# A change to a kernel

A Trainium2 kernel in Tile. Each change is traced through the code before it is run; then its result is given, and at the end why.

## The inputs

From the reference program:

~~~python
D_MODEL = 1024
BATCH = 1
SEQ = 256
DEPTH = 2
N_RET_HEADS = 4
RET_HEAD_DIM = 128
RET_WIDTH = N_RET_HEADS * RET_HEAD_DIM
POOL_WINDOWS = (2, 4, 8, 16)
POOL_GROUP_DIM = 128
POOL_WIDTH = len(POOL_WINDOWS) * POOL_GROUP_DIM
MIX_WIDTH = RET_WIDTH + POOL_WIDTH
IN_WIDTH = 4 * RET_WIDTH + POOL_WIDTH
CHUNK = 128
ROPE_BASE = 10000.0
CONV_WIDTH = 31
D_FF = -(-8 * D_MODEL // (3 * 256)) * 256
EPS = 1e-6
N_EVEN = (DEPTH + 1) // 2
N_ODD = DEPTH // 2
N_MIXERS = 2
CONV_WIDTH_2 = 3
HEAD_DIM = 64
N_Q_HEADS = D_MODEL // HEAD_DIM
N_KV_HEADS = 4
GROUP = N_Q_HEADS // N_KV_HEADS
WINDOW = 128
BLOCK = 128
D_FF_2 = ((8 * D_MODEL // 3 + 255) // 256) * 256
QKV_WIDTH = (N_Q_HEADS + 2 * N_KV_HEADS) * HEAD_DIM
N_CONV_LAYERS = (DEPTH + 1) // 2
N_ATTN_LAYERS = DEPTH // 2
_drawn_inputs = setup_inputs
def setup_inputs(seed=0):
    out = dict(first_inputs(seed))
    for name, value in second_inputs(seed + 1).items():
        if name != "x":
            out[name + "_2"] = value
    return out
def setup_inputs(seed=0):
    import zlib
    import numpy as np
    out = dict(_drawn_inputs(seed))
    spreads = {}
    factors = {'conv_b_pw1': 7.315,
     'conv_b_dw': 3.604,
     'conv_ln_b': 7.818,
     'conv_b_pw2': 4.713,
     'attn_q_gain_2': 5.508,
     'attn_k_gain_2': 7.588,
     'attn_sinks_2': 74.83}
    for name, (base, spread) in spreads.items():
        noise = np.random.default_rng([zlib.crc32(name.encode()), seed]).standard_normal(out[name].shape)
        drawn = base * np.exp(spread * noise) if base else spread * noise
        out[name] = __import__('jax').numpy.asarray(drawn.astype(out[name].dtype))
    for name, factor in factors.items():
        out[name] = (out[name] * factor).astype(out[name].dtype)
    return out
~~~

## The kernel

This version passes the check below. Parts that the changes do not touch are left out, as marked.

~~~python
import math
from contextlib import ExitStack
import numpy as np
import concourse.bass as bass
import concourse.tile as tile
from concourse import mybir
from concourse._compat import with_exitstack
F32 = mybir.dt.float32
F32R = mybir.dt.float32r
I32 = mybir.dt.int32
AF = mybir.ActivationFunctionType
ALU = mybir.AluOpType
AX = mybir.AxisListType
PSUM = bass.MemoryType.PSUM
P = 128
S = 256
D = 1024
DFF = 2816
NFB = DFF // 256
EPS = 1e-6
NTAP = 31
LAG = 3
AHEAD = 2
RING = 6
STAGE = 2
C_ID = 0
C_DIST = C_ID + 128
C_KDEC = C_DIST + 256
C_HALF = C_KDEC + 4
C_INVF = C_HALF + 16
C_END = C_INVF + 64
R_DMASK = 0
R_QDEC = 512
R_BAND = 1024
R_END = R_BAND + 12 * 128
def shape_constants():
    f = np.float32
    c = np.zeros((P, C_END), f)
    i = np.arange(P)
    c[:, C_ID:C_ID + P] = np.eye(P, dtype=f)
    prev = (P + i[:, None] - i[None, :]).astype(f)
    prev[i[None, :] <= i[:, None]] = 1e30
    own = (i[:, None] - i[None, :]).astype(f)
    own[i[None, :] > i[:, None]] = 1e30
    c[:, C_DIST:C_DIST + P] = prev
    c[:, C_DIST + P:C_DIST + 2 * P] = own
    lg = np.log1p(-(f(2.0) ** (f(-5.0) - np.arange(4, dtype=f)))).astype(f)
    idx = np.arange(P, dtype=f)
    c[:, C_KDEC:C_KDEC + 4] = np.exp(lg[None, :] * (f(127.0) - idx[:, None]))
    c[:, C_HALF:C_HALF + 16] = -0.5
    c[:, C_INVF:C_INVF + 64] = (f(10000.0) ** (-np.arange(64, dtype=f) / f(64)))[None, :]
    r = np.zeros((P, R_END), f)
    rel = idx[None, :] - idx[:, None]
    for h in range(4):
        m = np.where(rel >= 0, np.exp(lg[h] * np.maximum(rel, f(0))), f(0))
        r[:, R_DMASK + h * P:R_DMASK + (h + 1) * P] = m
        r[:, R_QDEC + h * P:R_QDEC + (h + 1) * P] = np.exp(lg[h] * (idx + f(1)))[None, :]
    for g, w in enumerate((2, 4, 8, 16)):
        s, t = i[:, None], i[None, :]
        inw = (s <= t) & (s > t - w)
        cnt = np.minimum(t + 1, w).astype(f)
        eye = np.eye(P, dtype=f)
        first = np.where(inw, f(1) / cnt, f(0)) - eye
        own_b = np.where(inw, f(1) / f(w), f(0)) - eye
        prv = np.where(s > t + P - w, f(1) / f(w), f(0))
        for n, m in enumerate((first, own_b, prv)):
            o = R_BAND + (g * 3 + n) * P
            r[:, o:o + P] = m
    return c, r
@with_exitstack
def block_kernel(ctx: ExitStack, tc: tile.TileContext, A: dict, out: bass.AP):
    nc = tc.nc
    sb = lambda name, bufs=1: ctx.enter_context(tc.tile_pool(name=name, bufs=bufs))
# ... lines 74 to 77 left out
    gpool = sb("gains", 2)
    tmp = sb("tmp", 2)
    acc_p = ctx.enter_context(tc.tile_pool(name="acc", bufs=5, space=PSUM))
    tp_p = ctx.enter_context(tc.tile_pool(name="tp", bufs=3, space=PSUM))
    def acc(name):
        return acc_p.tile([P, 512], F32, tag="acc", name=name)
    def tp(name):
        return tp_p.tile([P, 512], F32, tag="tp", name=name)
    cst = cp.tile([P, C_END], F32, tag="cst", name="cst")
    nc.sync.dma_start(out=cst, in_=A["consts"])
    ident = cst[:, C_ID:C_ID + P]
    h = []
    for hf in range(2):
        t = main.tile([P, D], F32, tag=f"h{hf}", name=f"h{hf}")
        nc.sync.dma_start(out=t, in_=A["x"][hf * P:(hf + 1) * P, :])
        h.append(t)
    def bcast(pool, tag, src, cols, bufs=None):
        kw = {} if bufs is None else {"bufs": bufs}
        t = pool.tile([P, cols], F32, tag=tag, name=tag, **kw)
        nc.scalar.dma_start(out=t, in_=src.partition_broadcast(P))
        return t
    def gain(src):
        return bcast(gpool, "gain", src, D)
    def small(name, cols=4, bufs=4):
        return tmp.tile([P, cols], F32, tag=f"s{cols}_{name}", name=name, bufs=bufs)
    stream = []
    def add_units(name):
        a = A[name]
        n = a.shape[0]
        first = len(stream)
        stream.extend(a[i] for i in range(n))
        return first, n
    loaded = {}
    def load(i):
        st = stg.tile([P, 2048], F32, tag="st", name=f"st{i}")
        nc.sync.dma_start(out=st, in_=stream[i])
        hi = ring.tile([P, 2048], F32R, tag="whi", name=f"whi{i}")
        lo = ring.tile([P, 2048], F32R, tag="wlo", name=f"wlo{i}")
        for c in range(2):
            s = slice(c * 1024, (c + 1) * 1024)
            nc.scalar.activation(out=hi[:, s], in_=st[:, s], func=AF.Copy)
            nc.vector.tensor_tensor(out=lo[:, s], in0=st[:, s], in1=hi[:, s].bitcast(F32), op=ALU.subtract)
        loaded[i] = (hi, lo)
    nload = [0]
    def ensure(i):
        while nload[0] <= min(i, len(stream) - 1):
            load(nload[0])
            nload[0] += 1
    def split(hi, lo, src, scale=None):
        if scale is None:
            nc.scalar.activation(out=hi, in_=src, func=AF.Copy)
            nc.vector.tensor_tensor(out=lo, in0=src, in1=hi.bitcast(F32), op=ALU.subtract)
        else:
            nc.scalar.activation(out=hi, in_=src, func=AF.Copy, scale=scale)
            nc.vector.scalar_tensor_tensor(out=lo, in0=src, scalar=scale, in1=hi.bitcast(F32),
                                           op0=ALU.mult, op1=ALU.subtract)
    def transposes(src, n, name):
        b = tp(name)
        for j in range(n):
            nc.tensor.transpose(out=b[:, j * P:(j + 1) * P], in_=src[:, j * P:(j + 1) * P], identity=ident)
        return b
    def new_xT(hf):
        return [[main.tile([P, 4, P], F32R, tag=f"x{k}{hf}{j}", name=f"x{k}{hf}{j}") for j in range(2)]
                for k in "hl"]
    def xk(x, kt):
        return x[0][kt // 4][:, kt % 4, :], x[1][kt // 4][:, kt % 4, :]
    def rstd_rows(hf):
        junk = tmp.tile([P, D], F32, tag="y", name="junk")
        ss = small("ss", 2)
        for c in range(2):
            s = slice(c * 512, (c + 1) * 512)
            nc.scalar.activation(out=junk[:, s], in_=h[hf][:, s], func=AF.Square, scale=1.0 / 32.0,
                                 accum_out=ss[:, c:c + 1])
        t = small("ms", 1)
        nc.vector.scalar_tensor_tensor(out=t, in0=ss[:, 0:1], scalar=EPS, in1=ss[:, 1:2],
                                       op0=ALU.add, op1=ALU.add)
        r = small("rs", 1)
        nc.gpsimd.tensor_tensor(out=r, in0=t, in1=cst[:, C_HALF:C_HALF + 1], op=ALU.pow)
        return r
    def to_xT(y, x):
        for j in range(2):
            b = transposes(y[:, j * 512:(j + 1) * 512], 4, "ytp")
            b3 = b.rearrange("p (a b) -> p a b", b=P)
            split(x[0][j], x[1][j], b3)
    def norm_to_xT(hf, g):
        r = rstd_rows(hf)
        y = tmp.tile([P, D], F32, tag="y", name="y")
        for c in range(2):
            s = slice(c * 512, (c + 1) * 512)
            nc.vector.scalar_tensor_tensor(out=y[:, s], in0=h[hf][:, s], scalar=r, in1=g[:, s],
                                           op0=ALU.mult, op1=ALU.mult)
        x = new_xT(hf)
        to_xT(y, x)
        return x
    def norm_in_place(hf, g):
        r = rstd_rows(hf)
        for c in range(2):
            s = slice(c * 512, (c + 1) * 512)
            nc.vector.scalar_tensor_tensor(out=h[hf][:, s], in0=h[hf][:, s], scalar=r, in1=g[:, s],
                                           op0=ALU.mult, op1=ALU.mult)
    def mm3(o, xh, xl, wh, wl, start, stop):
        nc.tensor.matmul(o, lhsT=xh, rhs=wh, start=start, stop=False)
        nc.tensor.matmul(o, lhsT=xh, rhs=wl, start=False, stop=False)
        nc.tensor.matmul(o, lhsT=xl, rhs=wh, start=False, stop=stop)
    phases = []
    class Wide:
        def __init__(self, name, get_x, block_done, begin=None, join=False):
            self.join = join
            self.first, self.n = add_units(name)
            self.get_x, self.block_done, self.begin = get_x, block_done, begin
            self.ps = {}
            phases.append(self)
        def step(self, hf, u, hi, lo):
            if u == 0 and self.begin:
                self.begin(hf)
            blk, kh = u // 2, u % 2
            if kh == 0:
                self.ps[hf] = acc(f"w{hf}")
            x = self.get_x(hf)
            o = self.ps[hf]
            for k in range(4):
                xh, xl = xk(x, kh * 4 + k)
                s = slice(k * 512, (k + 1) * 512)
                mm3(o, xh, xl, hi[:, s], lo[:, s], kh == 0 and k == 0, kh == 1 and k == 3)
            if kh == 1:
                self.block_done(hf, blk, o)
    class Out:
        join = False
        def __init__(self, name, get_k, done):
            self.first, self.n = add_units(name)
            self.get_k, self.done = get_k, done
            self.ps = {}
            phases.append(self)
        def step(self, hf, u, hi, lo):
            if u == 0:
                self.ps[hf] = [acc(f"o{hf}{c}") for c in range(2)]
            for k in range(2):
                xh, xl = self.get_k(hf, 2 * u + k)
                st, sp = u == 0 and k == 0, u == self.n - 1 and k == 1
                s = [slice(k * 1024 + c * 512, k * 1024 + (c + 1) * 512) for c in range(2)]
                o = self.ps[hf]
                for c in range(2):
                    nc.tensor.matmul(o[c], lhsT=xh, rhs=hi[:, s[c]], start=st, stop=False)
                    nc.tensor.matmul(o[c], lhsT=xh, rhs=lo[:, s[c]], start=False, stop=False)
                for c in range(2):
                    nc.tensor.matmul(o[c], lhsT=xl, rhs=hi[:, s[c]], start=False, stop=sp)
            if u == self.n - 1:
                self.done(hf, self.ps[hf])
    def residual(hf, ps):
        for c in range(2):
            s = slice(c * 512, (c + 1) * 512)
            nc.vector.tensor_tensor(out=h[hf][:, s], in0=ps[c], in1=h[hf][:, s], op=ALU.add)
    X = {}
    G = {}
    def scoped(name, bufs=1):
        cm = tc.tile_pool(name=name, bufs=bufs, reuse_waits="tile")
        return cm, cm.__enter__()
    state = {"cm": None}
    def open_mix(name):
        if state["cm"] is not None:
            state["cm"].__exit__(None, None, None)
        state["cm"], pool = scoped(name)
        state["pool"] = pool
        return pool
    def ffn(tag, w_gu, w_dn, after):
        act = {}
        def begin(hf):
            if hf == 0:
                open_mix("act" + tag)
        def block_done(hf, blk, o):
            pool = state["pool"]
            sg = tmp.tile([P, 256], F32, tag="sg", name="sg")
            nc.scalar.activation(out=sg, in_=o[:, 0:256], func=AF.Silu)
            gu = tmp.tile([P, 256], F32, tag="gu", name="gu")
            nc.vector.tensor_tensor(out=gu, in0=o[:, 256:512], in1=sg, op=ALU.mult)
            b = transposes(gu, 2, "gutp")
            ah = pool.tile([P, 256], F32R, tag=f"ah{hf}_{blk}", name="ah")
            al = pool.tile([P, 256], F32R, tag=f"al{hf}_{blk}", name="al")
            split(ah, al, b[:, 0:256])
            act[hf, blk] = (ah, al)
        def get_k(hf, kt):
            ah, al = act[hf, kt // 2]
            s = slice((kt % 2) * P, (kt % 2 + 1) * P)
            return ah[:, s], al[:, s]
        Wide(w_gu, lambda hf: X[hf], block_done, begin)
        Out(w_dn, get_k, after)
    def retention_phase():
        R = {}
        def begin(hf):
# ... lines 267 to 270 left out
            rc = pool.tile([P, R_END], F32, tag="rc", name="rc")
            nc.scalar.dma_start(out=rc, in_=A["ret_consts"])
            R["rc"] = rc
            pw = pool.tile([P, 4, P], F32, tag="pw", name="pw")
            nc.scalar.dma_start(out=pw, in_=A["pool_w"])
            R["pw"] = pw
            psc = pool.tile([P, 4], F32, tag="psc", name="psc")
# ... lines 278 to 280 left out
            posi = pool.tile([P, 2], I32, tag="posi", name="posi")
            nc.scalar.dma_start(out=posi, in_=A["positions"])
            posf = pool.tile([P, 2], F32, tag="posf", name="posf")
            nc.vector.tensor_copy(out=posf, in_=posi)
            ang = pool.tile([P, P], F32, tag="ropeA", name="ang")
# ... lines 286 to 288 left out
            kk = pool.tile([P, P], F32, tag="ropeB", name="kk")
# ... lines 290 to 304 left out
            cosd = pool.tile([P, 2, 2, 64], F32, tag="cosd", name="cosd")
            sins = pool.tile([P, 2, 2, 64], F32, tag="sins", name="sins")
# ... lines 307 to 315 left out
        def rope(hf, o, name):
            pool = R["pool"]
            ta = pool.tile([P, 4, 2, 64], F32, tag="ropeA", name="ropeA", bufs=1)
            tb = pool.tile([P, 4, 2, 64], F32, tag="ropeB", name="ropeB", bufs=1)
# ... lines 320 to 325 left out
            r = pool.tile([P, 512], F32, tag="roped", name=name, bufs=2)
# ... lines 327 to 329 left out
        def block_done(hf, blk, o):
            pool = R["pool"]
            t512 = lambda tag, bufs=1: pool.tile([P, 512], F32, tag=tag, name=tag, bufs=bufs)
# ... lines 333 to 358 left out
            elif blk == 2:
# ... lines 360 to 362 left out
                for hh in range(4):
                    s = slice(hh * P, (hh + 1) * P)
                    nc.tensor.matmul(ob[:, s], lhsT=R["sT", hf][:, s], rhs=v[:, s], start=True, stop=hf == 0)
                    if hf == 1:
                        nc.tensor.matmul(ob[:, s], lhsT=R["qTd"][:, s], rhs=R["kv"][:, s], start=False, stop=True)
                if hf == 0:
                    kvb = tp("kvb")
                    for hh in range(4):
                        s = slice(hh * P, (hh + 1) * P)
                        nc.tensor.matmul(kvb[:, s], lhsT=R["kd"][:, s], rhs=v[:, s], start=True, stop=True)
                    R["kv"] = t512("kv")
                    nc.scalar.activation(out=R["kv"], in_=kvb, func=AF.Copy)
                st = pool.tile([P, 4, 6], F32, tag="bst", name="bst", bufs=2)
                mv = pool.tile([P, 4, 2], F32, tag="bmv", name="bmv", bufs=2)
                for hh in range(4):
                    nc.vector.bn_stats(out=st[:, hh, :], in_=ob[:, hh * P:(hh + 1) * P])
                for hh in range(4):
                    nc.vector.bn_aggr(out=mv[:, hh, :], in_=st[:, hh, :])
                ve = small("ve", 4, 2)
                nc.vector.tensor_scalar(out=ve, in0=mv[:, :, 1], scalar1=EPS, scalar2=None, op0=ALU.add)
                rs = small("vr", 4, 2)
                nc.gpsimd.tensor_tensor(out=rs, in0=ve, in1=cst[:, C_HALF:C_HALF + 4], op=ALU.pow)
                on = t512("on", 2)
                for hh in range(4):
                    s = slice(hh * P, (hh + 1) * P)
                    nc.vector.tensor_scalar(out=on[:, s], in0=ob[:, s], scalar1=mv[:, hh, 0:1],
                                            scalar2=rs[:, hh:hh + 1], op0=ALU.subtract, op1=ALU.mult)
                nc.vector.tensor_tensor(out=on, in0=on, in1=R["rg"], op=ALU.mult)
                R["on", hf] = on
            elif blk == 3:
                u = t512("u", 2)
                nc.scalar.activation(out=u, in_=o, func=AF.Copy)
                R["u", hf] = u
                yb = tp("yb")
                for g in range(4):
                    s = slice(g * P, (g + 1) * P)
                    bo = R_BAND + (g * 3 + hf) * P
                    nc.tensor.matmul(yb[:, s], lhsT=u[:, s], rhs=rc[:, bo:bo + P], start=True, stop=hf == 0)
                    if hf == 1:
                        bo = R_BAND + (g * 3 + 2) * P
                        nc.tensor.matmul(yb[:, s], lhsT=R["u", 0][:, s], rhs=rc[:, bo:bo + P], start=False, stop=True)
                yT = t512("ropeB")
                nc.scalar.activation(out=yT, in_=yb, func=AF.Copy)
                pb = tp("pb")
                for g in range(4):
                    s = slice(g * P, (g + 1) * P)
                    nc.tensor.matmul(pb[:, s], lhsT=R["pw"][:, g, :], rhs=yT[:, s], start=True, stop=True)
                po = t512("po")
                nc.vector.tensor_tensor(out=po.rearrange("p (g t) -> p g t", g=4), in0=pb.rearrange("p (g t) -> p g t", g=4),
                                        in1=R["psc"].unsqueeze(2).to_broadcast([P, 4, P]), op=ALU.mult)
                R["po", hf] = po
            else:
                x = new_xT(hf)
                po3 = R["po", hf].rearrange("p (a b) -> p a b", b=P)
                split(x[0][1], x[1][1], po3)
                sg = t512("ropeA")
                nc.scalar.activation(out=sg, in_=o, func=AF.Silu)
                nc.vector.tensor_tensor(out=sg, in0=sg, in1=R["on", hf], op=ALU.mult)
                b = transposes(sg, 4, "rtp")
                split(x[0][0], x[1][0], b.rearrange("p (a b) -> p a b", b=P))
                X[hf] = x
        Wide("ret_w_in", lambda hf: X[hf], block_done, begin)
        order = [4, 5, 6, 7, 0, 1, 2, 3]
        def done(hf, ps):
            residual(hf, ps)
            if hf == 0:
                G["f"] = gain(A["ffn_norm_g0"])
            X[hf] = norm_to_xT(hf, G["f"])
        Out("mix_w_out", lambda hf, kt: xk(X[hf], order[kt]), done)
    def conformer_phase():
        R = {}
        def begin(hf):
            if hf == 1:
                return
            pool = open_mix("conf")
            R["pool"] = pool
            R["bp"] = bcast(pool, "bp1", A["conv_b_pw1"], 2048)
            sm = pool.tile([P, 8, NTAP + 3], F32, tag="cvs", name="cvs")
            nc.scalar.dma_start(out=sm, in_=A["conv_small"])
            R["sm"] = sm
            uT = pool.tile([P, 8, NTAP - 1 + S], F32, tag="uT", name="uT")
            nc.gpsimd.memset(uT[:, :, 0:NTAP - 1], 0.0)
            R["uT"] = uT
            R["acc"] = pool.tile([P, 8, S], F32, tag="dw", name="dw")
            for k in range(2):
                R["zn", k] = pool.tile([P, D], F32, tag=f"zn{k}", name=f"zn{k}")
        def block_done(hf, blk, o):
            pool = R["pool"]
            ab = pool.tile([P, 512], F32, tag="ab", name="ab", bufs=2)
            nc.vector.tensor_tensor(out=ab, in0=o, in1=R["bp"][:, blk * 512:(blk + 1) * 512], op=ALU.add)
            sg = tmp.tile([P, 256], F32, tag="sg", name="sg")
            nc.scalar.activation(out=sg, in_=ab[:, 256:512], func=AF.Sigmoid)
            u = tmp.tile([P, 256], F32, tag="gu", name="gu")
            nc.vector.tensor_tensor(out=u, in0=ab[:, 0:256], in1=sg, op=ALU.mult)
            b = transposes(u, 2, "utp")
            uT, dw, sm = R["uT"], R["acc"], R["sm"]
            o0 = NTAP - 1 + hf * P
            c0 = blk * 2
            nc.scalar.activation(out=uT[:, c0:c0 + 2, o0:o0 + P], in_=b[:, 0:256].rearrange("p (a b) -> p a b", b=P),
                                 func=AF.Copy)
            if hf == 0:
                return
            for k in range(NTAP):
                for c in (c0, c0 + 1):
                    if k == 0:
                        nc.vector.tensor_scalar(out=dw[:, c, :], in0=uT[:, c, 0:S], scalar1=sm[:, c, 0:1],
                                                scalar2=sm[:, c, NTAP:NTAP + 1], op0=ALU.mult, op1=ALU.add)
                    else:
                        nc.vector.scalar_tensor_tensor(out=dw[:, c, :], in0=uT[:, c, k:k + S], scalar=sm[:, c, k:k + 1],
                                                       in1=dw[:, c, :], op0=ALU.mult, op1=ALU.add)
            if blk < 3:
                return
            for half in range(2):
                layer_norm(half)
        def layer_norm(hf):
            dw, sm, pool = R["acc"], R["sm"], R["pool"]
            bp2 = G["bp2"]
            nc.vector.tensor_tensor(out=h[hf], in0=h[hf], in1=bp2, op=ALU.add)
            st = pool.tile([P, 2, 6], F32, tag="lst", name="lst", bufs=2)
            mv = pool.tile([P, 2], F32, tag="lmv", name="lmv", bufs=2)
            banks = []
            for j in range(2):
                b = tp("ztp")
                for c in range(4):
                    nc.tensor.transpose(out=b[:, c * P:(c + 1) * P], in_=dw[:, j * 4 + c, hf * P:(hf + 1) * P],
                                        identity=ident)
                zc = R["zn", hf][:, j * 512:(j + 1) * 512]
                nc.scalar.activation(out=zc, in_=b, func=AF.Copy)
                nc.vector.bn_stats(out=st[:, j, :], in_=b)
            nc.vector.bn_aggr(out=mv, in_=st)
            ve = small("lve", 1, 2)
            nc.vector.tensor_scalar(out=ve, in0=mv[:, 1:2], scalar1=EPS, scalar2=None, op0=ALU.add)
            rs = small("lrs", 1, 2)
            nc.gpsimd.tensor_tensor(out=rs, in0=ve, in1=cst[:, C_HALF:C_HALF + 1], op=ALU.pow)
            zn = R["zn", hf]
            x = new_xT(hf)
            for j in range(2):
                zc = zn[:, j * 512:(j + 1) * 512]
                nc.vector.tensor_scalar(out=zc, in0=zc, scalar1=mv[:, 0:1], scalar2=rs, op0=ALU.subtract, op1=ALU.mult)
                b = transposes(zc, 4, "ztp2")
                zs = pool.tile([P, 512], F32, tag="zs", name="zs", bufs=2)
                for c in range(4):
                    ct = j * 4 + c
                    s = slice(c * P, (c + 1) * P)
                    nc.scalar.activation(out=zs[:, s], in_=b[:, s], func=AF.Silu, scale=sm[:, ct, NTAP + 1:NTAP + 2],
                                         bias=sm[:, ct, NTAP + 2:NTAP + 3])
                split(x[0][j], x[1][j], zs.rearrange("p (a b) -> p a b", b=P))
            X[hf] = x
        Wide("conv_w_pw1", lambda hf: X[hf], block_done, begin, join=True)
        def done(hf, ps):
            residual(hf, ps)
            if hf == 0:
                G["f"] = gain(A["ffn_norm_g1"])
            X[hf] = norm_to_xT(hf, G["f"])
        Out("conv_w_pw2", lambda hf, kt: xk(X[hf], kt), done)
    def short_conv_phase():
        R = {}
        def begin(hf):
            if hf == 1:
                return
            pool = open_mix("sconv")
            R["pool"] = pool
            sm = pool.tile([P, 8, 3], F32, tag="scs", name="scs")
            nc.scalar.dma_start(out=sm, in_=A["conv_w_2"])
            R["sm"] = sm
            uT = pool.tile([P, 8, 2 + S], F32, tag="uT2", name="uT2")
            nc.gpsimd.memset(uT[:, :, 0:2], 0.0)
            R["uT"] = uT
            for hh in range(2):
                R["cT", hh] = pool.tile([P, 8, P], F32, tag=f"cT{hh}", name=f"cT{hh}")
                R["y", hh] = [[pool.tile([P, 4, P], F32R, tag=f"y{k}{hh}{j}", name=f"y{k}{hh}{j}") for j in range(2)]
                              for k in "hl"]
        def block_done(hf, blk, o):
            pool = R["pool"]
            if blk < 2:
                cn = pool.tile([P, 512], F32, tag="cn", name="cn", bufs=2)
                nc.scalar.activation(out=cn, in_=o, func=AF.Copy)
                b = transposes(cn, 4, "ctp")
                nc.scalar.activation(out=R["cT", hf][:, blk * 4:blk * 4 + 4, :], in_=b.rearrange("p (a b) -> p a b", b=P),
                                     func=AF.Copy)
                return
            c0 = (blk - 2) * 2
            bs = tmp.tile([P, 256], F32, tag="sg", name="sg")
            nc.scalar.activation(out=bs, in_=o[:, 0:256], func=AF.Copy)
            u = tmp.tile([P, 256], F32, tag="gu", name="gu")
            nc.vector.tensor_tensor(out=u, in0=o[:, 256:512], in1=bs, op=ALU.mult)
            b = transposes(u, 2, "utp")
            uT, sm = R["uT"], R["sm"]
            o0 = 2 + hf * P
            nc.scalar.activation(out=uT[:, c0:c0 + 2, o0:o0 + P], in_=b[:, 0:256].rearrange("p (a b) -> p a b", b=P),
                                 func=AF.Copy)
            y = pool.tile([P, 2, P], F32, tag="ysc", name="ysc", bufs=2)
            for k in range(3):
                for c in range(2):
                    src = uT[:, c0 + c, hf * P + k:hf * P + k + P]
                    w = sm[:, c0 + c, k:k + 1]
                    if k == 0:
                        nc.vector.tensor_scalar(out=y[:, c, :], in0=src, scalar1=w, scalar2=None, op0=ALU.mult)
                    else:
                        nc.vector.scalar_tensor_tensor(out=y[:, c, :], in0=src, scalar=w, in1=y[:, c, :],
                                                       op0=ALU.mult, op1=ALU.add)
            nc.vector.tensor_tensor(out=y, in0=y, in1=R["cT", hf][:, c0:c0 + 2, :], op=ALU.mult)
            yt = R["y", hf]
            j, kk = c0 // 4, c0 % 4
            split(yt[0][j][:, kk:kk + 2, :], yt[1][j][:, kk:kk + 2, :], y)
        Wide("conv_w_in_2", lambda hf: X[hf], block_done, begin)
        def done(hf, ps):
            residual(hf, ps)
            if hf == 0:
                G["f"] = gain(A["norm_ffn_2_0"])
            X[hf] = norm_to_xT(hf, G["f"])
        Out("conv_w_out_2", lambda hf, kt: xk(R["y", hf], kt), done)
    def attention_phase():
        R = {}
        def begin(hf):
            if hf == 1:
                return
            pool = open_mix("attn")
            R["pool"] = pool
            at = pool.tile([P, 16 + 16 + 64 + 64], F32, tag="atc", name="atc")
            nc.scalar.dma_start(out=at, in_=A["attn_small"].partition_broadcast(P))
            R["nslope"], R["sink"] = at[:, 0:16], at[:, 16:32]
            R["qg"], R["kg"] = at[:, 32:96], at[:, 96:160]
            R["kT"] = pool.tile([P, 4, S], F32, tag="kT", name="kT")
            R["V"] = pool.tile([P, 2, 4, 64], F32, tag="V", name="V")
        def head_norm(o, n, name):
            pool = R["pool"]
            sq = pool.tile([P, n, 64], F32, tag="sq", name="sq", bufs=1)
# ... lines 591 to 597 left out
            nrm = pool.tile([P, n, 64], F32, tag=f"nrm{n}", name=name, bufs=1)
            nc.vector.tensor_tensor(out=nrm, in0=o, in1=rr[:, 0:n].unsqueeze(2).to_broadcast([P, n, 64]), op=ALU.mult)
            return nrm
        def block_done(hf, blk, o):
            pool = R["pool"]
            kT, V = R["kT"], R["V"]
            if blk == 0:
                nc.scalar.activation(out=V[:, hf, :, :], in_=o[:, 256:512].rearrange("p (h d) -> p h d", h=4), func=AF.Copy)
                kn = head_norm(o[:, 0:256].rearrange("p (h d) -> p h d", h=4), 4, "kn")
                kd = pool.tile([P, 4, 2, 64], F32, tag="kdup", name="kdup", bufs=1)
# ... lines 608 to 618 left out
            qT = pool.tile([P, 4, P], F32, tag="qTa", name="qTa", bufs=2)
# ... lines 620 to 623 left out
            ao = pool.tile([P, 8, 64], F32, tag="ao", name="ao", bufs=2)
            for gi in range(2):
                kv = qb * 2 + gi
                heads = [kv * 4 + i for i in range(4)]
                sS = pool.tile([P, 4, nk], F32, tag="sS", name="sS", bufs=2)
# ... lines 629 to 657 left out
                pT = pool.tile([P, nb, 4, P], F32, tag="pT", name="pT", bufs=2)
# ... lines 659 to 674 left out
            if qb == 0:
                bt = transposes(ao.rearrange("p a b -> p (a b)"), 4, "atp")
                t = pool.tile([P, 4, P], F32, tag="aoT", name="aoT", bufs=2)
# ... lines 678 to 685 left out
        Wide("attn_w_qkv_2", lambda hf: X[hf], block_done, begin)
        def done(hf, ps):
            residual(hf, ps)
            if hf == 0:
                G["f"] = gain(A["norm_ffn_2_1"])
            X[hf] = norm_to_xT(hf, G["f"])
        Out("attn_w_o_2", lambda hf, kt: xk(X[hf], kt), done)
    def to_layer1(hf, ps):
        residual(hf, ps)
        if hf == 0:
            G["m"] = gain(A["mixer_norm_g1"])
            G["bp2"] = gain(A["conv_b_pw2"])
        X[hf] = norm_to_xT(hf, G["m"])
    def to_block2(hf, ps):
        residual(hf, ps)
        if hf == 0:
            G["fin"] = gain(A["final_norm_g"])
            G["m"] = gain(A["norm_mixer_2_0"])
        norm_in_place(hf, G["fin"])
        X[hf] = norm_to_xT(hf, G["m"])
    def to_attn(hf, ps):
        residual(hf, ps)
        if hf == 0:
            G["m"] = gain(A["norm_mixer_2_1"])
        X[hf] = norm_to_xT(hf, G["m"])
    def finish(hf, ps):
        for c in range(2):
            s = slice(c * 512, (c + 1) * 512)
            nc.vector.tensor_tensor(out=h[hf][:, s], in0=ps[c], in1=h[hf][:, s], op=ALU.add)
            nc.sync.dma_start(out=out[hf * P:(hf + 1) * P, s], in_=h[hf][:, s])
    retention_phase()
# ... lines 717 to 725 left out
    for hf in range(2):
# ... lines 727 to 729 left out
    def step(hf, i):
        ph, u = seq[i]
        hi, lo = loaded[ph.first + u]
        ph.step(hf, u, hi, lo)
    behind = []
    for i in range(n):
# ... lines 736 to 738 left out
        last = seq[i][1] == seq[i][0].n - 1
        keep = 0 if i == n - 1 or (last and seq[i][0].join) else LAG
        while len(behind) > keep:
            j = behind.pop(0)
# ... lines 743 to 745 left out
def _wide(w):
    n = w.shape[1] // 512
    return w.reshape(2, 4, P, n, 512).transpose(3, 0, 2, 1, 4).reshape(2 * n, P, 2048)
def _out(w):
    k = w.shape[0] // 256
    return w.reshape(k, 2, P, D).transpose(0, 2, 1, 3).reshape(k, P, 2048)
def _pairs(a, b, width=256):
    n = a.shape[1] // width
    return np.stack([a.reshape(-1, n, width), b.reshape(-1, n, width)], axis=2).reshape(a.shape[0], -1)
def _layout(i):
    a = {}
    a["x"] = i["x"].reshape(S, D)
    a["positions"] = i["positions"].reshape(2, P).T
    a["consts"], a["ret_consts"] = shape_constants()
    w = i["ret_w_in"][0]
    a["ret_w_in"] = _wide(np.concatenate([w[:, 0:1536], w[:, 2048:2560], w[:, 1536:2048]], axis=1))
    a["ret_norm_g"] = i["ret_norm_g"][0]
    a["pool_w"] = i["pool_w"][0].transpose(1, 0, 2)
    a["pool_scale"] = i["pool_scale"][0].reshape(4, P).T
    w = i["mix_w_out"][0]
    a["mix_w_out"] = _out(np.concatenate([w[512:], w[:512]], axis=0))
    for l in range(2):
        a[f"mixer_norm_g{l}"] = i["mixer_norm_g"][l]
# ... lines 769 to 771 left out
        a[f"norm_mixer_2_{l}"] = i["norm_mixer_2"][l]
        a[f"norm_ffn_2_{l}"] = i["norm_ffn_2"][l]
        w = i["ffn_w_gate_up_2"][l]
        a[f"ffn_gu2_{l}"] = _wide(_pairs(w[:, :DFF], w[:, DFF:]))
        a[f"ffn_dn2_{l}"] = _out(i["ffn_w_down_2"][l])
    a["final_norm_g"] = i["final_norm_g"]
    w = i["conv_w_pw1"][0]
    a["conv_w_pw1"] = _wide(_pairs(w[:, :D], w[:, D:]))
    b = i["conv_b_pw1"]
    a["conv_b_pw1"] = _pairs(b[:, :D], b[:, D:]).reshape(-1)
    rows = np.concatenate([i["conv_w_dw"][0], i["conv_b_dw"], i["conv_ln_g"], i["conv_ln_b"]], axis=0)
    a["conv_small"] = rows.reshape(NTAP + 3, 8, P).transpose(2, 1, 0)
    a["conv_w_pw2"] = _out(i["conv_w_pw2"][0])
    a["conv_b_pw2"] = i["conv_b_pw2"][0]
    w = i["conv_w_in_2"][0]
    a["conv_w_in_2"] = _wide(np.concatenate([w[:, D:2 * D], _pairs(w[:, :D], w[:, 2 * D:])], axis=1))
    a["conv_w_2"] = i["conv_w_2"][0].reshape(3, 8, P).transpose(2, 1, 0)
    a["conv_w_out_2"] = _out(i["conv_w_out_2"][0])
    w = i["attn_w_qkv_2"][0]
    a["attn_w_qkv_2"] = _wide(np.concatenate([w[:, 1024:], w[:, :1024]], axis=1))
    f = np.float32
    nslope = -np.exp2(f(-8.0) * np.arange(1, 17, dtype=f) / f(16))
    a["attn_small"] = np.concatenate([nslope.astype(f), i["attn_sinks_2"][0], i["attn_q_gain_2"][0],
                                      i["attn_k_gain_2"][0]])
    a["attn_w_o_2"] = _out(i["attn_w_o_2"][0])
    return a
def kernel(**inputs):
    import concourse.bacc as _bacc
# ... lines 800 to 802 left out
    for name, a in _layout({k: np.asarray(v) for k, v in inputs.items()}).items():
        a = np.ascontiguousarray(a)
        arrays[f"in_{name}_dram"] = a
        aps[name] = nc.dram_tensor(f"in_{name}_dram", a.shape, mybir.dt.from_np(a.dtype), kind="ExternalInput").ap()
    o = nc.dram_tensor("out_0_dram", (S, D), mybir.dt.float32, kind="ExternalOutput").ap()
    with tile.TileContext(nc) as tc:
        block_kernel(tc, aps, o)
    r = _run(nc, [arrays], core_ids=[0])
    return np.asarray(r.results[0]["out_0_dram"]).reshape(1, S, D)
~~~

## The check

Each version is built for the chip and then run in the instruction-level simulator with its race detector on. The run must end, and the outputs must be finite and agree with the reference within bounds. A version can fail by a data race, a semaphore race, a deadlock, NaN or inf, wrong values, a read of memory that it has not written, or a refusal by the build. The simulator fills memory that was never written with NaN and refuses most reads of bytes that still belong to an earlier tile. Tile gives a tile its slot at its first write; tiles of one tag take their slots in the order in which the code first writes them, while other ready work may be reordered; a deadlock over slots is found when the kernel is built. The race detector takes semaphore waits and drains, with what follows from them, as order. Queue order serves between TensorE's matmuls and transposes, except in the row-tile case below; on another engine it does not order a compute instruction's write after an earlier compute instruction's read, whatever the distance. It also counts as data races, when nothing orders them, two engines on one PSUM bank and 32-partition quadrant, reads included; two matmuls from different row tiles of one tiling mode into one bank and quadrant; and two Pool instructions in which different Q7 cores both read or both write the same 16 partitions, the cores being counted from each operand's start partition. A wait on an engine's compute instruction covers its earlier compute instructions. Most reads of SBUF or PSUM bytes last written under another tensor's name are refused, padding included.

## Change 1, to the kernel above

~~~diff
--- before.py
+++ after.py
@@ -20,6 +20,7 @@
 EPS = 1e-6
 NTAP = 31
 LAG = 3
+NDVE = 3
 AHEAD = 2
 RING = 6
 STAGE = 2
@@ -28,7 +29,8 @@
 C_KDEC = C_DIST + 256
 C_HALF = C_KDEC + 4
 C_INVF = C_HALF + 16
-C_END = C_INVF + 64
+C_M32 = C_INVF + 64
+C_END = C_M32 + 32
 R_DMASK = 0
 R_QDEC = 512
 R_BAND = 1024
@@ -49,6 +51,7 @@
     c[:, C_KDEC:C_KDEC + 4] = np.exp(lg[None, :] * (f(127.0) - idx[:, None]))
     c[:, C_HALF:C_HALF + 16] = -0.5
     c[:, C_INVF:C_INVF + 64] = (f(10000.0) ** (-np.arange(64, dtype=f) / f(64)))[None, :]
+    c[:, C_M32:C_M32 + 32] = np.tile(np.eye(32, dtype=f), (4, 1))
     r = np.zeros((P, R_END), f)
     rel = idx[None, :] - idx[:, None]
     for h in range(4):
@@ -440,73 +443,120 @@
             sm = pool.tile([P, 8, NTAP + 3], F32, tag="cvs", name="cvs")
             nc.scalar.dma_start(out=sm, in_=A["conv_small"])
             R["sm"] = sm
-            uT = pool.tile([P, 8, NTAP - 1 + S], F32, tag="uT", name="uT")
-            nc.gpsimd.memset(uT[:, :, 0:NTAP - 1], 0.0)
-            R["uT"] = uT
-            R["acc"] = pool.tile([P, 8, S], F32, tag="dw", name="dw")
+            w4 = pool.tile([P, 32, 8], F32, tag="w4", name="w4")
+            nc.scalar.dma_start(out=w4, in_=A["conv_w4"])
+            R["w4"] = w4
             for k in range(2):
                 R["zn", k] = pool.tile([P, D], F32, tag=f"zn{k}", name=f"zn{k}")
+                R["st", k] = pool.tile([P, 4, 6], F32, tag=f"lst{k}", name="lst")
+        def diagonals(ct):
+            w = R["pool"].tile([P, 4, 8, 32], F32, tag="wd", name="wd", bufs=3)
+            nc.gpsimd.tensor_tensor(out=w.rearrange("p a b c -> p (a b) c"),
+                                    in0=cst[:, C_M32:C_M32 + 32].unsqueeze(1).to_broadcast([P, 32, 32]),
+                                    in1=R["w4"][:, ct * 4:ct * 4 + 4, :].rearrange("p a b -> p (a b)").unsqueeze(2)
+                                    .to_broadcast([P, 32, 32]), op=ALU.mult)
+            return w
+        def new_u(ct):
+            pool = R["pool"]
+            if ct < NDVE:
+                t = pool.tile([P, NTAP - 1 + S], F32, tag=f"uT{ct}", name="uT")
+                nc.gpsimd.memset(t[:, 0:NTAP - 1], 0.0)
+            else:
+                t = pool.tile([P, 4, 32 + S], F32, tag="u4", name="u4", bufs=3)
+                nc.gpsimd.memset(t[:, :, 0:32], 0.0)
+                R["wd", ct] = diagonals(ct)
+            R["u", ct] = t
         def block_done(hf, blk, o):
             pool = R["pool"]
+            sm = R["sm"]
             ab = pool.tile([P, 512], F32, tag="ab", name="ab", bufs=2)
             nc.vector.tensor_tensor(out=ab, in0=o, in1=R["bp"][:, blk * 512:(blk + 1) * 512], op=ALU.add)
             sg = tmp.tile([P, 256], F32, tag="sg", name="sg")
             nc.scalar.activation(out=sg, in_=ab[:, 256:512], func=AF.Sigmoid)
-            u = tmp.tile([P, 256], F32, tag="gu", name="gu")
-            nc.vector.tensor_tensor(out=u, in0=ab[:, 0:256], in1=sg, op=ALU.mult)
-            b = transposes(u, 2, "utp")
-            uT, dw, sm = R["uT"], R["acc"], R["sm"]
-            o0 = NTAP - 1 + hf * P
-            c0 = blk * 2
-            nc.scalar.activation(out=uT[:, c0:c0 + 2, o0:o0 + P], in_=b[:, 0:256].rearrange("p (a b) -> p a b", b=P),
-                                 func=AF.Copy)
+            cts = (2 * blk, 2 * blk + 1)
+            for k, ct in enumerate(cts):
+                if hf == 0:
+                    new_u(ct)
+                s = slice(k * P, (k + 1) * P)
+                if ct < NDVE:
+                    u = pool.tile([P, P], F32, tag="un", name="un", bufs=2)
+                    nc.vector.tensor_tensor(out=u, in0=ab[:, s], in1=sg[:, s], op=ALU.mult)
+                    b = transposes(u, 1, "utp")
+                    o0 = NTAP - 1 + hf * P
+                    nc.scalar.activation(out=R["u", ct][:, o0:o0 + P], in_=b[:, 0:P], func=AF.Copy)
+                else:
+                    u = pool.tile([P, 4, 4, 32], F32, tag="ur", name="ur", bufs=2)
+                    four = lambda t: t[:, s].rearrange("p (g c) -> p g c", c=32).unsqueeze(2).to_broadcast([P, 4, 4, 32])
+                    nc.vector.tensor_tensor(out=u, in0=four(ab), in1=four(sg), op=ALU.mult)
+                    b = transposes(u.rearrange("p a b c -> p (a b c)"), 4, "utp")
+                    b3 = b.rearrange("p (a b) -> p a b", b=P)
+                    for r in range(4):
+                        rows = slice(r * 32, (r + 1) * 32)
+                        o0 = 28 + r + hf * P
+                        if r < 3:
+                            nc.scalar.activation(out=R["u", ct][rows, :, o0:o0 + P], in_=b3[rows], func=AF.Copy)
+                        else:
+                            nc.vector.tensor_copy(out=R["u", ct][rows, :, o0:o0 + P], in_=b3[rows])
             if hf == 0:
                 return
-            for k in range(NTAP):
-                for c in (c0, c0 + 1):
-                    if k == 0:
-                        nc.vector.tensor_scalar(out=dw[:, c, :], in0=uT[:, c, 0:S], scalar1=sm[:, c, 0:1],
-                                                scalar2=sm[:, c, NTAP:NTAP + 1], op0=ALU.mult, op1=ALU.add)
+            dw = pool.tile([P, 2, S], F32, tag="dw", name="dw", bufs=2)
+            for k, ct in enumerate(cts):
+                if ct >= NDVE:
+                    ps = acc("cv")
+                    u4, w = R["u", ct], R["wd", ct]
+                    for m in range(8):
+                        for g in range(4):
+                            nc.tensor.matmul(ps[g * 32:(g + 1) * 32, 0:S], lhsT=w[:, g, m, :],
+                                             rhs=u4[:, g, 28 - 4 * m:28 - 4 * m + S], start=m == 0, stop=m == 7,
+                                             tile_position=(0, g * 32))
+                    nc.scalar.activation(out=dw[:, k, :], in_=ps[:, 0:S], func=AF.Identity,
+                                         bias=sm[:, ct, NTAP:NTAP + 1])
+            for t in range(NTAP):
+                for k, ct in enumerate(cts):
+                    if ct >= NDVE:
+                        continue
+                    uT = R["u", ct]
+                    if t == 0:
+                        nc.vector.tensor_scalar(out=dw[:, k, :], in0=uT[:, 0:S], scalar1=sm[:, ct, 0:1],
+                                                scalar2=sm[:, ct, NTAP:NTAP + 1], op0=ALU.mult, op1=ALU.add)
                     else:
-                        nc.vector.scalar_tensor_tensor(out=dw[:, c, :], in0=uT[:, c, k:k + S], scalar=sm[:, c, k:k + 1],
-                                                       in1=dw[:, c, :], op0=ALU.mult, op1=ALU.add)
+                        nc.vector.scalar_tensor_tensor(out=dw[:, k, :], in0=uT[:, t:t + S], scalar=sm[:, ct, t:t + 1],
+                                                       in1=dw[:, k, :], op0=ALU.mult, op1=ALU.add)
+            b = tp("ztp")
+            for half in range(2):
+                for k in range(2):
+                    nc.tensor.transpose(out=b[:, half * 256 + k * P:half * 256 + (k + 1) * P],
+                                        in_=dw[:, k, half * P:(half + 1) * P], identity=ident)
+            for half in range(2):
+                s = slice(half * 256, (half + 1) * 256)
+                nc.scalar.activation(out=R["zn", half][:, blk * 256:(blk + 1) * 256], in_=b[:, s], func=AF.Copy)
+                nc.vector.bn_stats(out=R["st", half][:, blk, :], in_=b[:, s])
             if blk < 3:
                 return
             for half in range(2):
                 layer_norm(half)
         def layer_norm(hf):
-            dw, sm, pool = R["acc"], R["sm"], R["pool"]
-            bp2 = G["bp2"]
-            nc.vector.tensor_tensor(out=h[hf], in0=h[hf], in1=bp2, op=ALU.add)
-            st = pool.tile([P, 2, 6], F32, tag="lst", name="lst", bufs=2)
+            sm, pool = R["sm"], R["pool"]
             mv = pool.tile([P, 2], F32, tag="lmv", name="lmv", bufs=2)
-            banks = []
-            for j in range(2):
-                b = tp("ztp")
-                for c in range(4):
-                    nc.tensor.transpose(out=b[:, c * P:(c + 1) * P], in_=dw[:, j * 4 + c, hf * P:(hf + 1) * P],
-                                        identity=ident)
-                zc = R["zn", hf][:, j * 512:(j + 1) * 512]
-                nc.scalar.activation(out=zc, in_=b, func=AF.Copy)
-                nc.vector.bn_stats(out=st[:, j, :], in_=b)
-            nc.vector.bn_aggr(out=mv, in_=st)
+            nc.vector.bn_aggr(out=mv, in_=R["st", hf])
             ve = small("lve", 1, 2)
             nc.vector.tensor_scalar(out=ve, in0=mv[:, 1:2], scalar1=EPS, scalar2=None, op0=ALU.add)
             rs = small("lrs", 1, 2)
             nc.gpsimd.tensor_tensor(out=rs, in0=ve, in1=cst[:, C_HALF:C_HALF + 1], op=ALU.pow)
             zn = R["zn", hf]
             x = new_xT(hf)
-            for j in range(2):
-                zc = zn[:, j * 512:(j + 1) * 512]
+            for j in range(4):
+                zc = zn[:, j * 256:(j + 1) * 256]
                 nc.vector.tensor_scalar(out=zc, in0=zc, scalar1=mv[:, 0:1], scalar2=rs, op0=ALU.subtract, op1=ALU.mult)
-                b = transposes(zc, 4, "ztp2")
-                zs = pool.tile([P, 512], F32, tag="zs", name="zs", bufs=2)
-                for c in range(4):
-                    ct = j * 4 + c
-                    s = slice(c * P, (c + 1) * P)
-                    nc.scalar.activation(out=zs[:, s], in_=b[:, s], func=AF.Silu, scale=sm[:, ct, NTAP + 1:NTAP + 2],
-                                         bias=sm[:, ct, NTAP + 2:NTAP + 3])
-                split(x[0][j], x[1][j], zs.rearrange("p (a b) -> p a b", b=P))
+                b = transposes(zc, 2, "ztp2")
+                zs = pool.tile([P, 2, P], F32, tag="zs", name="zs", bufs=2)
+                for c in range(2):
+                    ct = j * 2 + c
+                    nc.scalar.activation(out=zs[:, c, :], in_=b[:, c * P:(c + 1) * P], func=AF.Silu,
+                                         scale=sm[:, ct, NTAP + 1:NTAP + 2], bias=sm[:, ct, NTAP + 2:NTAP + 3])
+                kk = slice((j % 2) * 2, (j % 2) * 2 + 2)
+                split(x[0][j // 2][:, kk, :], x[1][j // 2][:, kk, :], zs)
+            nc.vector.tensor_tensor(out=h[hf], in0=h[hf], in1=G["bp2"], op=ALU.add)
             X[hf] = x
         Wide("conv_w_pw1", lambda hf: X[hf], block_done, begin, join=True)
         def done(hf, ps):
@@ -781,6 +831,8 @@
     a["conv_b_pw1"] = _pairs(b[:, :D], b[:, D:]).reshape(-1)
     rows = np.concatenate([i["conv_w_dw"][0], i["conv_b_dw"], i["conv_ln_g"], i["conv_ln_b"]], axis=0)
     a["conv_small"] = rows.reshape(NTAP + 3, 8, P).transpose(2, 1, 0)
+    taps = np.concatenate([i["conv_w_dw"][0][::-1], np.zeros((1, D), i["conv_w_dw"].dtype)], axis=0)
+    a["conv_w4"] = taps.reshape(8, 4, 32, 32).transpose(1, 3, 2, 0).reshape(P, 32, 8)
     a["conv_w_pw2"] = _out(i["conv_w_pw2"][0])
     a["conv_b_pw2"] = i["conv_b_pw2"][0]
     w = i["conv_w_in_2"][0]
~~~

### Trace

1. The hunks, in the diff's order.
- `NDVE = 3` is new. `C_M32`/`C_END` widen `cst` from 468 to 500 columns, and `shape_constants` fills four stacked 32x32 identities.
- `begin`: `uT` and `dw` go; `w4` and `lst0`/`lst1` come.
- `diagonals`/`new_u`: tags `wd` (3), `uT0..2` (1 each) and `u4` (3).
- `block_done`: tags `un` and `ur`, per-quadrant copies from PSUM, `dw` with two buffers, column-tiled matmuls into `acc("cv")`, and transposes per block.
- `layer_norm`: four pieces of 256; `zs` shrinks; the bp2 addition moves to the end.
- `_layout`: `conv_w4`.

2. Are the taps right? `taps[j]` is the original tap 30-j, with `taps[31]` = 0. The reshape to (8,4,32,32) gives j = 4m+r and channel = 32q+c. The transpose puts r*32+c on partitions, q next and m last, so the shape is [128,32,8]. `diagonals(ct)` writes w[p,g,m,c'] = M32[p,c'] * w4[p,4ct+g,m]. Only p%32 == c' survives, so each matmul sums the four r rows of one channel. The layouts agree.

3. Are the shifts right? Row group r stores u[t] at column 28+r+t. The matmul reads from 28-4m, so output t sees u[t-4m-r] = u[t-j]. For m=0 it reads 28..283, for m=3 16..271, and for m=7 0..255. Row group 0 holds written data up to 155+128 = 283, and group 3 up to 286 of 288. The memset of 0..31 supplies the zeros, and the copies starting at 28, 29, 30 and 31 overwrite its tail afterwards. No unwritten column is read.

4. The replicated transpose: `four(ab)` yields [P,g,1,c] broadcast to [P,4,4,32], which is three free dimensions, and the flat order is g*128+r*32+c. Transposing block g puts r*32+c on partitions, so `b3[rows]` is [32,4,128] from partitions 0, 32, 64 or 96. Sources and destinations start in the same quadrant. ScalarE and VectorE touch different quadrants of one bank; accesses of one tile are tracked as well. Closed by `rows = slice(r * 32, (r + 1) * 32)`.

5. The matmuls: for ct=3, m=0 starts g=0..3 at output partitions 0, 32, 64 and 96, then m=1..7 accumulate. The Trainium skill's PSUM page says that the first-matmul flag clears the bank by written quadrant, so g=1's start leaves g=0 intact. All use row tile 0 with K=128, so no two row tiles meet. The column positions match the output's start partition. The activation reads `ps[:, 0:S]`, and all 128 partitions by 256 columns are written.

6. Does `u4` with three slots deadlock? Tiles are needed for ct 3,4,5,6,7. Half 1 trails by three steps, as far as the printed lines show. Half 0 at u=3 takes ct3, and at u=5 ct4 and ct5. Half 1's u=3 follows half 0's u=6 and frees ct3. Half 0's u=7 takes ct6 in that slot; ct7 must wait for ct4, read last by half 1's u=5, which stands later in the code. Does half 1's block 2 wait on ct7? Its `acc`, `ab`, `sg` and `ur` slots are freed without ct7. The blocked ct7 transpose result holds one of three `tp` banks, and the other two serve the later blocks. No later `u4` or `wd` tile is first written. Units 4..7 plus two ahead fit six ring slots. The later work is ready and can pass, so no cycle shows.

7. Statistics: blocks 0..3 fill `st[half][:, blk, :]`, each of 256 channels, before `bn_aggr`. `zn` receives columns blk*256 on. The `zs` pieces j=0..3 go to x tile j//2 at positions 0:2 or 2:4. For j=3 that is channels 768..1023. The bp2 addition still precedes the residual addition to h, which follows the Out phase. The values agree.

8. Space outside the mixer pool, in bytes per partition. The pool-creating lines 74 to 77 are left out; `RING = 6` and `STAGE = 2` are taken as the buffer counts, and 6 equals LAG+1+AHEAD.
- Ring: 2 tags x 6 x 8192 = 98304. Staging: 2 x 8192 = 16384.
- h: 2 x 4096 = 8192. x: 8 x 2048 = 16384. Gains: 2 x 4096 = 8192.
- `y`: 8192. `sg` and `gu`: 4096. `cst`: 2000, padded to 2016.
- Small tiles: about 900.
- Sum: about 162660.

9. The `conf` pool after the change: bp1 8192, cvs 1088, w4 1024, zn 8192, lst 192, wd 3 x 4096 = 12288, uT 3 x 1152 = 3456, u4 3 x 4608 = 13824, ab 4096, un 1024, ur 4096, dw 4096, lmv 64, zs 2048. The sum is 63680. The total is about 226340.

10. Against the limit: the Trainium skill's SBUF page gives 224 KiB active and about 208 KiB usable once the DMA descriptor scratch is taken, 212992 bytes. The excess is about 13300 bytes. Is the count itself at odds with the passing code? Before, `conf` held bp1 8192, cvs 1088, uT 9152, dw 8192, zn 8192, ab 4096, zs 4096 and about 260 of statistics, 43270 in all. That total is about 205900 and fits. The feed-forward pool holds 2 x 11 x 2 x 1024 = 45056, total about 207700, which fits too. Both sit just below 212992, consistent with that limit. Against the full 229376 the new total would fit with about 3000 bytes left, so the verdict hinges on the reserved scratch.

11. Could earlier pools' bytes help? `open_mix` exits the previous mixer pool before opening `conf`, so that is already counted. All `conf` tags coexist inside one pool, and `wd` and `u4` keep three slots each. Nothing lowers the sum.

12. Weighing: taps, shifts, PSUM use and slot order close. The fault met first would be SBUF allocation of the `conf` pool, found at build on every schedule. The forecast is a build refusal for lack of space; the residual doubt is the hidden pool lines and the exact usable size.

Verdict before the run: the build refuses it (chance of passing: 29 in 100).

### Result

The version was refused by the build.

~~~text
ValueError: Not enough space for pool "conf" with 62.1875 kb per partition, max_allocated=0 in MemoryType.SB. There was 48.8125 kb per partition left
  Pool allocated at kernel.py:237
  line 861, in kernel: block_kernel(tc, aps, o)
~~~

## Trying a fix

Steps 8 to 10 found this: step 9's 63680 bytes are the message's 62.1875 kb for "conf". The build had 48.8125 kb, 49984 bytes, left. At least 13696 must go; idle "y" and "gu" slots and a shorter-lived "wd" supply it without narrower convolution.

~~~diff
--- before.py
+++ after.py
@@ -451,5 +451,5 @@
                 R["st", k] = pool.tile([P, 4, 6], F32, tag=f"lst{k}", name="lst")
         def diagonals(ct):
-            w = R["pool"].tile([P, 4, 8, 32], F32, tag="wd", name="wd", bufs=3)
+            w = R["pool"].tile([P, 4, 8, 32], F32, tag="wd", name="wd", bufs=1)
             nc.gpsimd.tensor_tensor(out=w.rearrange("p a b c -> p (a b) c"),
                                     in0=cst[:, C_M32:C_M32 + 32].unsqueeze(1).to_broadcast([P, 32, 32]),
@@ -465,10 +465,9 @@
                 t = pool.tile([P, 4, 32 + S], F32, tag="u4", name="u4", bufs=3)
                 nc.gpsimd.memset(t[:, :, 0:32], 0.0)
-                R["wd", ct] = diagonals(ct)
             R["u", ct] = t
         def block_done(hf, blk, o):
             pool = R["pool"]
             sm = R["sm"]
-            ab = pool.tile([P, 512], F32, tag="ab", name="ab", bufs=2)
+            ab = tmp.tile([P, 512], F32, tag="y", name="ab")
             nc.vector.tensor_tensor(out=ab, in0=o, in1=R["bp"][:, blk * 512:(blk + 1) * 512], op=ALU.add)
             sg = tmp.tile([P, 256], F32, tag="sg", name="sg")
@@ -480,5 +479,5 @@
                 s = slice(k * P, (k + 1) * P)
                 if ct < NDVE:
-                    u = pool.tile([P, P], F32, tag="un", name="un", bufs=2)
+                    u = tmp.tile([P, P], F32, tag="gu", name="un")
                     nc.vector.tensor_tensor(out=u, in0=ab[:, s], in1=sg[:, s], op=ALU.mult)
                     b = transposes(u, 1, "utp")
@@ -504,5 +503,5 @@
                 if ct >= NDVE:
                     ps = acc("cv")
-                    u4, w = R["u", ct], R["wd", ct]
+                    u4, w = R["u", ct], diagonals(ct)
                     for m in range(8):
                         for g in range(4):
@@ -550,5 +549,5 @@
                 nc.vector.tensor_scalar(out=zc, in0=zc, scalar1=mv[:, 0:1], scalar2=rs, op0=ALU.subtract, op1=ALU.mult)
                 b = transposes(zc, 2, "ztp2")
-                zs = pool.tile([P, 2, P], F32, tag="zs", name="zs", bufs=2)
+                zs = tmp.tile([P, 2, P], F32, tag="gu", name="zs")
                 for c in range(2):
                     ct = j * 2 + c
~~~

Two fewer "wd" buffers free 8192 bytes; moving "ab", "un" and "zs" frees 4096, 1024 and 2048. "conf" falls to 48320, 1664 below the limit. Making `diagonals(ct)` beside its matmuls keeps one buffer from waiting across halves. The shared "y" and "gu" slots close no visible cycle. The remaining doubts are ct 7's wait for a "u4" slot and a later pool hidden by this refusal; a pass is likelier than not. Chance of passing: 72 in 100.

The patched version passed the check.

The patched version passed, which shows that the smaller pool fits and that the `u4` order builds; it was not run on a chip. The patch cures the fault by shrinking the pool. It gives up the overlap of building one channel tile's diagonals during another's matmuls, and ties `ab`, `un` and `zs` to shared slots. One buffer each for `ur` and `dw` would pay for a second `wd`; no run tried that, or any hunk alone.

## Why change 1 failed

The build rule is plain: a pool must fit the bytes left when it opens, whatever the order of its uses. About 208 KiB per partition is usable, by the Trainium skill's SBUF page, and the message's bytes left plus step 8's sum come within 348 bytes of it. Before the change the old "conf" tiles, 43200 bytes with padding, stayed inside that room. The removed `uT` and full-length `dw` freed less than `u4`, `wd` and the staging tiles took.

On a chip. The build refuses this version, so no program exists and nothing reaches a chip.

The trace in hindsight. The forecast was right. Steps 8 to 10 decided it. Step 10's excess of "about 13300 bytes" is in truth 13696. Step 10 also says "about 260 of statistics, 43270 in all" for the old pool; the padded tiles are 128 + 64 = 192, giving 43200, which changes nothing.

Step 8 rested on the left-out pool lines, with `RING` and `STAGE` taken as buffer counts. With about 212,800 usable, the message puts the outside use at about 162,800, against the 162660 summed. The result settles step 10's doubt in favour of the reserved scratch. Step 6's slot question was not reached by the refused build; the patched version keeps three `u4` slots and passes with one `wd` slot, whose tile is now made beside its matmuls.

To carry over. When a change adds or enlarges tiles in an SBUF pool, or raises a `bufs`, sum every tag's largest tile, padded, times its `bufs`, together with the pools still open. Compare that with about 208 KiB per partition, not 224.
